# Layer-1 neighbourhood attention: score matmuls over the full partition range, with zero-padded per-head queries prepared on GpSimd

A Trainium2 kernel in raw Bass, reviewed for correctness before it was run.

## The reference

~~~python
import jax, jax.numpy as jnp
from jax import lax
import numpy as np
D_MODEL = 1024
BATCH = 1
SEQ = 128
DEPTH = 2
DEC_BATCH = 1
DEC_SEQ = 512
PAST_LEN = 128
GRID_W = 64
N_MIXERS = 2
N_MLA_LAYERS = (DEPTH + 1) // 2
N_NAT_LAYERS = DEPTH // 2
MLA_HEADS = 16
MLA_NOPE_DIM = 64
MLA_ROPE_DIM = 32
MLA_V_DIM = 64
MLA_Q_LORA = 384
MLA_KV_LORA = 256
MLA_IN_DIM = MLA_Q_LORA + MLA_KV_LORA + MLA_ROPE_DIM
MLA_SCALE = (MLA_NOPE_DIM + MLA_ROPE_DIM) ** -0.5
ROPE_THETA = 10000.0
NAT_HEADS = 16
NAT_HEAD_DIM = D_MODEL // NAT_HEADS
NAT_SCALE = NAT_HEAD_DIM ** -0.5
WIN_H = 8
WIN_W = 16
Q_COLS = WIN_W
K_COLS = 2 * WIN_W
N_COL_BLOCKS = GRID_W // Q_COLS
N_EXPERTS = 16
N_GROUPS = 4
EXPERTS_PER_GROUP = N_EXPERTS // N_GROUPS
TOPK_GROUPS = 1
TOP_K = 2
D_EXPERT = 256
Q_BLOCK = 128
NORM_EPS = 1e-6
NEG_INF = -1e30
kernel_name = 'hybrid_mla_natten_grouped_moe_diffusion_step'
def rmsnorm(x, g):
    xf = x.astype(jnp.float32)
    xf = xf * lax.rsqrt(jnp.mean(xf * xf, axis=-1, keepdims=True) + NORM_EPS)
    return (xf * g.astype(jnp.float32)).astype(x.dtype)
def ada_modulation(cond, w, b):
    mod = jax.nn.silu(cond) @ w + b
    return [m[:, None, :] for m in jnp.split(mod, 6, axis=-1)]
def modulate(h, shift, scale):
    return h * (1.0 + scale) + shift
def axial_rope_angles(n_tokens):
    t = jnp.arange(n_tokens)
    row = (t // GRID_W).astype(jnp.float32)
    col = (t % GRID_W).astype(jnp.float32)
    n_freq = MLA_ROPE_DIM // 4
    inv_freq = ROPE_THETA ** (-jnp.arange(n_freq, dtype=jnp.float32) / n_freq)
    return row[:, None] * inv_freq, col[:, None] * inv_freq
def rotate_pairs(x, ang):
    x1, x2 = jnp.split(x, 2, axis=-1)
    cos = jnp.cos(ang).astype(x.dtype)
    sin = jnp.sin(ang).astype(x.dtype)
    return jnp.concatenate([x1 * cos - x2 * sin, x1 * sin + x2 * cos], axis=-1)
def apply_axial_rope(x, ang_row, ang_col):
    half = MLA_ROPE_DIM // 2
    return jnp.concatenate([rotate_pairs(x[..., :half], ang_row),
                            rotate_pairs(x[..., half:], ang_col)], axis=-1)
def blocked_attention(q, k, v, scale):
    B, S, H, Dk = q.shape
    nb = S // Q_BLOCK
    qb = jnp.moveaxis(q.reshape(B, nb, Q_BLOCK, H, Dk), 1, 0)
    def one_block(q_blk):
        s = jnp.einsum('bqhd,bkhd->bhqk', q_blk, k).astype(jnp.float32) * scale
        p = jax.nn.softmax(s, axis=-1).astype(v.dtype)
        return jnp.einsum('bhqk,bkhd->bqhd', p, v)
    out = lax.map(one_block, qb)
    return jnp.moveaxis(out, 0, 1).reshape(B, S, H, v.shape[-1])
def mla_compress(h, w_in, q_norm, w_uq, kv_norm):
    B, S, _ = h.shape
    lat = h @ w_in
    c_q = lat[..., :MLA_Q_LORA]
    c_kv = lat[..., MLA_Q_LORA:MLA_Q_LORA + MLA_KV_LORA]
    k_rope = lat[..., MLA_Q_LORA + MLA_KV_LORA:]
    q = (rmsnorm(c_q, q_norm) @ w_uq).reshape(B, S, MLA_HEADS, MLA_NOPE_DIM + MLA_ROPE_DIM)
    return q, rmsnorm(c_kv, kv_norm), k_rope
def mla_attend(q, c_kv, k_rope, w_ukv, w_o):
    B, S = q.shape[0], q.shape[1]
    T = c_kv.shape[1]
    kv = (c_kv @ w_ukv).reshape(B, T, MLA_HEADS, MLA_NOPE_DIM + MLA_V_DIM)
    k_nope, v = kv[..., :MLA_NOPE_DIM], kv[..., MLA_NOPE_DIM:]
    k = jnp.concatenate([k_nope, jnp.broadcast_to(k_rope[:, :, None, :], (B, T, MLA_HEADS, MLA_ROPE_DIM))], axis=-1)
    o = blocked_attention(q, k, v, MLA_SCALE)
    return o.reshape(B, S, MLA_HEADS * MLA_V_DIM) @ w_o
def nat_qkv(h, w_qkv):
    B, S, _ = h.shape
    q, k, v = jnp.split(h @ w_qkv, 3, axis=-1)
    shp = (B, S, NAT_HEADS, NAT_HEAD_DIM)
    return q.reshape(shp), k.reshape(shp), v.reshape(shp)
def neighbourhood_attention(q, k, v, k_ctx, v_ctx, rpb):
    B, S, H, Dh = q.shape
    rows = S // GRID_W
    kh = min(WIN_H, rows)
    r = np.arange(rows)
    row_idx = np.clip(r - kh // 2, 0, rows - kh)[:, None] + np.arange(kh)
    cb = np.arange(N_COL_BLOCKS)
    col_idx = np.clip(cb * Q_COLS - WIN_W // 2, 0, GRID_W - K_COLS)[:, None] + np.arange(K_COLS)
    q_col = cb[:, None] * Q_COLS + np.arange(Q_COLS)
    q_cs = np.clip(q_col - WIN_W // 2, 0, GRID_W - WIN_W)
    valid = (col_idx[:, None, :] >= q_cs[:, :, None]) & (col_idx[:, None, :] < q_cs[:, :, None] + WIN_W)
    d_row = row_idx - r[:, None] + (WIN_H - 1)
    d_col = np.clip(col_idx[:, None, :] - q_col[:, :, None] + (WIN_W - 1), 0, 2 * WIN_W - 2)
    bias = rpb.astype(jnp.float32)[:, d_row[:, None, None, :, None], d_col[None, :, :, None, :]]
    bias = jnp.where(valid[None, None, :, :, None, :], bias, NEG_INF)
    bias = bias.reshape(H, rows, N_COL_BLOCKS, Q_COLS, kh * K_COLS)
    qg = q.reshape(B, rows, N_COL_BLOCKS, Q_COLS, H, Dh)
    kg = k.reshape(B, rows, GRID_W, H, Dh)[:, row_idx][:, :, :, col_idx]
    vg = v.reshape(B, rows, GRID_W, H, Dh)[:, row_idx][:, :, :, col_idx]
    s_loc = jnp.einsum('brnqhd,brankhd->bhrnqak', qg, kg).astype(jnp.float32)
    s_loc = s_loc.reshape(B, H, rows, N_COL_BLOCKS, Q_COLS, kh * K_COLS) * NAT_SCALE + bias
    s_ctx = jnp.einsum('brnqhd,bchd->bhrnqc', qg, k_ctx).astype(jnp.float32) * NAT_SCALE
    p = jax.nn.softmax(jnp.concatenate([s_loc, s_ctx], axis=-1), axis=-1).astype(v.dtype)
    n_loc = kh * K_COLS
    p_loc = p[..., :n_loc].reshape(B, H, rows, N_COL_BLOCKS, Q_COLS, kh, K_COLS)
    p_ctx = p[..., n_loc:]
    o = (jnp.einsum('bhrnqak,brankhd->brnqhd', p_loc, vg)
         + jnp.einsum('bhrnqc,bchd->brnqhd', p_ctx, v_ctx))
    return o.reshape(B, S, H * Dh)
def grouped_moe(h, w_router, router_bias, w_gate, w_up, w_down):
    shp = h.shape
    t = h.reshape(-1, shp[-1])
    T = t.shape[0]
    scores = jax.nn.sigmoid((t @ w_router).astype(jnp.float32))
    biased = scores + router_bias.astype(jnp.float32)
    grp = biased.reshape(T, N_GROUPS, EXPERTS_PER_GROUP)
    group_score = jnp.sum(lax.top_k(grp, 2)[0], axis=-1)
    _, top_group = lax.top_k(group_score, TOPK_GROUPS)
    group_mask = jnp.sum(jax.nn.one_hot(top_group, N_GROUPS, dtype=jnp.float32), axis=1)
    expert_mask = jnp.repeat(group_mask, EXPERTS_PER_GROUP, axis=-1) > 0
    _, top_e = lax.top_k(jnp.where(expert_mask, biased, NEG_INF), TOP_K)
    w_sel = jnp.take_along_axis(scores, top_e, axis=-1)
    w_sel = w_sel / jnp.sum(w_sel, axis=-1, keepdims=True)
    gates = jnp.sum(jax.nn.one_hot(top_e, N_EXPERTS, dtype=jnp.float32) * w_sel[..., None], axis=1)
    act = jax.nn.silu(jnp.einsum('td,edf->tef', t, w_gate)) * jnp.einsum('td,edf->tef', t, w_up)
    act = act * gates.astype(act.dtype)[..., None]
    return jnp.einsum('tef,efd->td', act, w_down).reshape(shp)
def setup_inputs(seed: int = 0) -> dict:
    key = jax.random.key(seed)
    ks = jax.random.split(key, 27)
    nrm = jax.random.normal
    f32 = jnp.float32
    D = D_MODEL
    return {
        'x_prompt': nrm(ks[0], (BATCH, SEQ, D), f32),
        'x_sample': nrm(ks[1], (DEC_BATCH, DEC_SEQ, D), f32),
        'cache_mla_ckv': nrm(ks[2], (DEC_BATCH, N_MLA_LAYERS, PAST_LEN, MLA_KV_LORA), f32),
        'cache_mla_krope': nrm(ks[3], (DEC_BATCH, N_MLA_LAYERS, PAST_LEN, MLA_ROPE_DIM), f32),
        'cache_nat_k': nrm(ks[4], (DEC_BATCH, N_NAT_LAYERS, PAST_LEN, NAT_HEADS, NAT_HEAD_DIM), f32),
        'cache_nat_v': nrm(ks[5], (DEC_BATCH, N_NAT_LAYERS, PAST_LEN, NAT_HEADS, NAT_HEAD_DIM), f32),
        'c': nrm(ks[6], (DEC_BATCH, D), f32),
        'c_ctx': nrm(ks[7], (D,), f32),
        'w_ada': nrm(ks[8], (DEPTH, D, 6 * D), f32) * (0.5 * D ** -0.5),
        'b_ada': nrm(ks[9], (DEPTH, 6 * D), f32) * 0.02,
        'norm_mix': 1.0 + 0.02 * nrm(ks[10], (DEPTH, D), f32),
        'norm_ffn': 1.0 + 0.02 * nrm(ks[11], (DEPTH, D), f32),
        'norm_final': 1.0 + 0.02 * nrm(ks[12], (D,), f32),
        'mla_w_in': nrm(ks[13], (N_MLA_LAYERS, D, MLA_IN_DIM), f32) * D ** -0.5,
        'mla_q_norm': 1.0 + 0.02 * nrm(ks[14], (N_MLA_LAYERS, MLA_Q_LORA), f32),
        'mla_w_uq': nrm(ks[15], (N_MLA_LAYERS, MLA_Q_LORA, MLA_HEADS * (MLA_NOPE_DIM + MLA_ROPE_DIM)), f32) * MLA_Q_LORA ** -0.5,
        'mla_kv_norm': 1.0 + 0.02 * nrm(ks[16], (N_MLA_LAYERS, MLA_KV_LORA), f32),
        'mla_w_ukv': nrm(ks[17], (N_MLA_LAYERS, MLA_KV_LORA, MLA_HEADS * (MLA_NOPE_DIM + MLA_V_DIM)), f32) * MLA_KV_LORA ** -0.5,
        'mla_w_o': nrm(ks[18], (N_MLA_LAYERS, MLA_HEADS * MLA_V_DIM, D), f32) * (MLA_HEADS * MLA_V_DIM) ** -0.5,
        'nat_w_qkv': nrm(ks[19], (N_NAT_LAYERS, D, 3 * D), f32) * D ** -0.5,
        'nat_rpb': nrm(ks[20], (N_NAT_LAYERS, NAT_HEADS, 2 * WIN_H - 1, 2 * WIN_W - 1), f32) * 0.1,
        'nat_w_o': nrm(ks[21], (N_NAT_LAYERS, D, D), f32) * D ** -0.5,
        'w_router': nrm(ks[22], (D, N_EXPERTS), f32) * D ** -0.5,
        'router_bias': nrm(ks[23], (N_EXPERTS,), f32) * 0.01,
        'moe_w_gate': nrm(ks[24], (DEPTH, N_EXPERTS, D, D_EXPERT), f32) * D ** -0.5,
        'moe_w_up': nrm(ks[25], (DEPTH, N_EXPERTS, D, D_EXPERT), f32) * D ** -0.5,
        'moe_w_down': nrm(ks[26], (DEPTH, N_EXPERTS, D_EXPERT, D), f32) * D_EXPERT ** -0.5,
    }
def reference(x_prompt, x_sample, cache_mla_ckv, cache_mla_krope, cache_nat_k, cache_nat_v,
              c, c_ctx, w_ada, b_ada, norm_mix, norm_ffn, norm_final,
              mla_w_in, mla_q_norm, mla_w_uq, mla_kv_norm, mla_w_ukv, mla_w_o,
              nat_w_qkv, nat_rpb, nat_w_o, w_router, router_bias,
              moe_w_gate, moe_w_up, moe_w_down):
    B, S, D = x_prompt.shape
    n_lat = x_sample.shape[1]
    ang_row, ang_col = axial_rope_angles(n_lat)
    xc, xs = x_prompt, x_sample
    new_ckv, new_krope, new_k, new_v = [], [], [], []
    for layer in range(DEPTH):
        sh_a_c, sc_a_c, g_a_c, sh_f_c, sc_f_c, g_f_c = ada_modulation(c_ctx[None, :], w_ada[layer], b_ada[layer])
        sh_a_s, sc_a_s, g_a_s, sh_f_s, sc_f_s, g_f_s = ada_modulation(c, w_ada[layer], b_ada[layer])
        hc = modulate(rmsnorm(xc, norm_mix[layer]), sh_a_c, sc_a_c)
        hs = modulate(rmsnorm(xs, norm_mix[layer]), sh_a_s, sc_a_s)
        j = layer // N_MIXERS
        if layer % N_MIXERS == 0:
            q_c, ckv_c, kr_c = mla_compress(hc, mla_w_in[j], mla_q_norm[j], mla_w_uq[j], mla_kv_norm[j])
            out_c = mla_attend(q_c, ckv_c, kr_c, mla_w_ukv[j], mla_w_o[j])
            new_ckv.append(ckv_c)
            new_krope.append(kr_c)
            q_s, ckv_s, kr_s = mla_compress(hs, mla_w_in[j], mla_q_norm[j], mla_w_uq[j], mla_kv_norm[j])
            q_s = jnp.concatenate([q_s[..., :MLA_NOPE_DIM],
                                   apply_axial_rope(q_s[..., MLA_NOPE_DIM:], ang_row[:, None, :], ang_col[:, None, :])], axis=-1)
            kr_s = apply_axial_rope(kr_s, ang_row, ang_col)
            out_s = mla_attend(q_s,
                               jnp.concatenate([ckv_s, cache_mla_ckv[:, j]], axis=1),
                               jnp.concatenate([kr_s, cache_mla_krope[:, j]], axis=1),
                               mla_w_ukv[j], mla_w_o[j])
        else:
            q_c, k_c, v_c = nat_qkv(hc, nat_w_qkv[j])
            out_c = blocked_attention(q_c, k_c, v_c, NAT_SCALE).reshape(B, S, D) @ nat_w_o[j]
            new_k.append(k_c)
            new_v.append(v_c)
            q_s, k_s, v_s = nat_qkv(hs, nat_w_qkv[j])
            out_s = neighbourhood_attention(q_s, k_s, v_s, cache_nat_k[:, j], cache_nat_v[:, j], nat_rpb[j]) @ nat_w_o[j]
        xc = xc + g_a_c * out_c
        xs = xs + g_a_s * out_s
        hc = modulate(rmsnorm(xc, norm_ffn[layer]), sh_f_c, sc_f_c)
        hs = modulate(rmsnorm(xs, norm_ffn[layer]), sh_f_s, sc_f_s)
        xc = xc + g_f_c * grouped_moe(hc, w_router, router_bias, moe_w_gate[layer], moe_w_up[layer], moe_w_down[layer])
        xs = xs + g_f_s * grouped_moe(hs, w_router, router_bias, moe_w_gate[layer], moe_w_up[layer], moe_w_down[layer])
    y_prompt = rmsnorm(xc, norm_final)
    y_sample = rmsnorm(xs, norm_final)
    return (y_prompt, y_sample, jnp.stack(new_ckv, axis=1), jnp.stack(new_krope, axis=1),
            jnp.stack(new_k, axis=1), jnp.stack(new_v, axis=1))
_drawn_inputs = setup_inputs
def setup_inputs(seed=0):
    import zlib
    import numpy as np
    out = dict(_drawn_inputs(seed))
    spreads = {}
    factors = {'cache_mla_krope': 3.547,
     'norm_mix': 2.925,
     'norm_final': 8.266,
     'mla_q_norm': 6.083,
     'mla_kv_norm': 2.739,
     'nat_rpb': 6.993,
     'cache_nat_k': 8.0,
     'cache_nat_v': 8.0}
    for name, (base, spread) in spreads.items():
        noise = np.random.default_rng([zlib.crc32(name.encode()), seed]).standard_normal(out[name].shape)
        drawn = base * np.exp(spread * noise) if base else spread * noise
        out[name] = __import__('jax').numpy.asarray(drawn.astype(out[name].dtype))
    for name, factor in factors.items():
        out[name] = (out[name] * factor).astype(out[name].dtype)
    return out
~~~

## The kernel before

This version passed the check below.

Parts that the change does not touch are left out, as marked.

~~~python
from contextlib import ExitStack
import numpy as np
import concourse.bass as bass
from concourse import mybir
F32 = mybir.dt.float32
I32 = mybir.dt.int32
U32 = mybir.dt.uint32
ALU = mybir.AluOpType
ACT = mybir.ActivationFunctionType
AXX = mybir.AxisListType.X
P = 128
D = 1024
KD = D // P
NT = 5
CTX = 4
TOK = NT * P
DEPTH = 2
GRID_W, ROWS = 64, 8
H = 16
NOPE, ROPE, VD = 64, 32, 64
QD = NOPE + ROPE
QL, KVL = 384, 256
IN_DIM = QL + KVL + ROPE
MLA_SCALE = float(QD) ** -0.5
NAT_SCALE = 64.0 ** -0.5
E, G4, DE = 16, 4, 256
EPS = 1e-6
NEG = -1e30
LOCAL = 256
KEY0 = [0, 64, 192, 256]
VARIANT = [0, 1, 1, 2]
TOEP = 63
TSTART = [31, 23, 15]
TLEN = (TOEP - 15) * 8
XTILES = 9
MAXT = E + XTILES
SLOTS = (MAXT + 1) * P
NH = 768
MZ = 1340
C_ID, C_TRI, C_ONE = 0, 128, 256
C_MASK = 384
C_COS, C_SIN = 896, 960
C_TOK = 1024
# ... lines 44 to 46 left out
C_EPS = 1073
C_EVEN = 1074
NCONST = 1078
def constants():
# ... lines 51 to 54 left out
    c[:, C_ONE:C_ONE + P] = 1.0
    qc, kc = p // ROWS, np.arange(LOCAL) // ROWS
    for n, (q0, k0) in enumerate(((0, 0), (48, 32))):
        q, k = q0 + qc[:, None], k0 + kc[None, :]
        start = np.clip(q - 8, 0, GRID_W - 16)
        c[:, C_MASK + n * LOCAL:C_MASK + (n + 1) * LOCAL] = np.where((k >= start) & (k < start + 16), 0.0, -NEG)
    inv = (10000.0 ** (-np.arange(8, dtype=np.float32) / 8)).astype(np.float32)
    for t in range(4):
# ... lines 63 to 73 left out
def build(nc, a, o):
    with ExitStack() as ctx:
        def sem(name):
            return ctx.enter_context(nc.semaphore(name))
        def sb(name, n, parts=P, dt=F32):
            return ctx.enter_context(nc.sbuf_tensor(name, [parts, n], dt))
        const = sb("const", NCONST)
        X = sb("resid", NT * D)
        W = sb("weights", 3 * 4096)
        HT = sb("ht", KD * TOK)
        R = sb("rows", 6 * D)
        BIG = sb("big", 20480)
        vecT = sb("vecT", 16)
        condT = sb("condT", 16)
        modrow = sb("modrow", 512)[0:2, :]
        latG = sb("latG", QL + KVL)
        st = sb("stats", 160)
        rt = sb("route", 1340 + 96)
        rti = sb("slot_of", 2 * NT, P, U32)
        rtx = sb("tiles", 32, 1, I32)
        wrt = sb("wrouter", KD * E)
        info = sb("info", 8)
        PS = ctx.enter_context(nc.psum_tensor("PS", [P, 8 * 512], F32))
# ... lines 97 to 106 left out
            assert off + n <= 20480
            v = BIG[:, off:off + n]
            return v if k is None else v.rearrange("p (k n) -> p k n", k=k)
        def bank(b, n=512, at=0):
            return PS[:, b * 512 + at:b * 512 + at + n]
        hT = HT[:, :].rearrange("p (k t) -> p k t", k=KD)
        O = HT[:, :].rearrange("p (t n) -> p t n", t=NT)
        OT = big(0, 5120, KD)
        HB = [big(7296 + i * D, D) for i in range(NT)]
        tmpw = [big(13824 + i * 512, 512) for i in range(2)]
        lat = big(0, NT * IN_DIM, NT)
        q = big(0, 7680, NT)
        kn = big(7680, 6144, 6)
        mv = big(13824, 6144, 6)
        krw = big(19968, 192, 6)
        cqT = R[:, 0:1920].rearrange("p (k t) -> p k t", k=3)
        ckvT = R[:, 1920:3456].rearrange("p (k t) -> p k t", k=2)
        qTh = [R[:, i * 640:(i + 1) * 640] for i in range(2)]
        Pm = [R[:, 1280 + i * 640:1280 + (i + 1) * 640] for i in range(2)]
        PTm = [R[:, 2560 + i * 640:2560 + (i + 1) * 640] for i in range(2)]
        kTh = [R[:, 3840 + i * 768:3840 + (i + 1) * 768] for i in range(2)]
        ckc = R[:, 5376:5632]
        ropet = rt[:, 0:1024].rearrange("p (n h x i) -> p n h x i", n=4, h=H, x=2)
        qT = big(0, 5120, KD)
        kT = big(5120, 5120, KD)
        nv = big(10240, 5120, NT)
        nvs = big(15360, 3072, 3)
        kcr = big(15360, 1024)
        kout = big(16384, 1024)
        nvc = big(18432, 1024)
        kcT = big(19456, 1024, KD)
        biasb = [R[:, i * 1152:(i + 1) * 1152].rearrange("p (v k) -> p v k", v=3) for i in range(2)]
        Pn = [R[:, 2304 + i * 384:2304 + (i + 1) * 384] for i in range(2)]
        PTn = [R[:, 3072 + i * 384:3072 + (i + 1) * 384] for i in range(2)]
        gat = HB[0:2]
        gatT = big(11776, D, KD)
        sig = big(12800, DE)
        actv = big(13056, DE)
        actT = big(13312, DE, 2)
        yb = [big(13568 + i * D, D) for i in range(2)]
        cy = [[big(15616 + (2 * i + c) * D, D) for c in range(2)] for i in range(2)]
        vecs = big(7000, P)
        toep = BIG[0:H, 12416:12416 + 2 * ROWS * TOEP * ROWS].rearrange("h (v r d a) -> h v r d a", v=2, r=ROWS, a=ROWS)
        rpbs = BIG[0:H, 4500:4500 + 31 * 15].rearrange("h (d r) -> h d r", r=15)
        zero = big(3400, D)
        def ada_bias(i):
            return rt[0:2, 0:1024] if 6 <= i < 12 else BIG[0:2, 5632:6656]
        modD = nc.dram_tensor("modrows", [DEPTH, 2, 6 * D], F32).ap()
        toepD = nc.dram_tensor("toeplitz", [16, H, 2 * ROWS, TLEN], F32).ap()
        hD = [nc.dram_tensor(f"hrows{l}", [TOK, D], F32).ap() for l in range(DEPTH)]
        slotD = [nc.dram_tensor(f"slots{l}", [SLOTS, 2], F32).ap() for l in range(DEPTH)]
        yD = nc.dram_tensor("yrows", [MAXT * P, D], F32).ap()
        s_const, s_x, s_vec, s_par, s_ck = (sem(n) for n in ("const_in", "x_in", "vec_in", "gains_and_router_in", "mlacache_in"))
        s_zero, s_yz, s_toep, s_toepd, s_rpb = (sem(n) for n in (
            "zeroed", "scratch_zeroed", "toep_built", "toep_stored", "rpb_in"))
        s_vt, s_vc, s_cond, s_sg = (sem(n) for n in ("vec_transposed", "vec_copied", "cond_ready", "cond_sigmoid"))
        s_dve, s_pool, s_act = sem("dve_chain"), sem("pool_chain"), sem("act_chain")
        NORMS = ("m0", "f0", "m1", "f1", "fin")
        n_sd, n_rs, n_ha, n_h, n_hd, n_tr, n_ta, n_td = (sem(f"norm_{n}") for n in (
            "sqrt", "rstd", "scaled", "h_pool", "h_dve", "transposed", "hT_act", "hT_dve"))
        n_st = sem("norm_stored")
        STORED = ("f0", "f1", "fin")
        def stored(norm):
            return 16 * NT * (STORED.index(norm) + 1)
        def upto(norm, tiles):
            return NORMS.index(norm) * NT + tiles
        x_rdy = sem("x_ready")
        r_ab = sem("rows_in")
        r_g = sem("gates_in")
        m_mm, m_b, m_cp, m_st = (sem(f"ada_{n}") for n in ("products", "bias_in", "rows", "stored"))
        w_in = [[sem(f"w{g}_in{i}") for i in range(3)] for g in range(2)]
        w_used = [sem(f"w{g}_used") for g in range(2)]
        g_mm, g_ed = ({n: sem(f"{n}_{x}") for n in ("win", "uq", "wo0", "vproj", "wo1")} for x in ("done", "taken_dve"))
        g_ea = {n: sem(f"{n}_taken_act") for n in ("win", "uq", "vproj")}
        l_sd, l_rs, l_n, l_tr, l_ta, l_td, l_rope, l_qr, k_rt, k_rc = (sem(n) for n in (
            "lat_sqrt", "lat_rstd", "lat_normed", "lat_transposed", "lat_T_act", "lat_T_dve",
            "k_rope_ready", "q_rope_ready", "krope_transposed", "krope_copied"))
        ATT = (0, 1)
        a_u, a_f = [sem(f"att{l}_unit_filled") for l in ATT], [sem("att0_unit_free")]
        a_mx, a_ex, a_ri, a_pt, a_pe, a_pv, a_o, o_tr, o_ta, o_td = (sem(f"att_{n}") for n in (
            "max", "exp", "rinv", "pT", "pT_sbuf", "pv", "o", "oT", "oT_act", "oT_dve"))
        def tiles_(l, n):
            return l * H * NT + n
        b_in = [sem(f"bias_in{i}") for i in range(2)]
        b_ok = sem("bias_masked")
        qk_mm, qk_ea, qk_ed = sem("qkT_done"), sem("qkT_act"), sem("qkT_dve")
        kc_in, kc_tr, kc_ta, kc_td = sem("natcache_in"), sem("kcT_transposed"), sem("kcT_act"), sem("kcT_dve")
        ko_tr, ko_ca, ko_cd, ko_out = (sem(n) for n in ("kout_transposed", "kout_act", "kout_dve", "kout_stored"))
        vs_in = [sem(f"v_shifted{j}") for j in range(2)]
        rr_lg, rr_sg, rr_m, rr_cnt, rr_pos, rr_sc, rr_tab = (sem(n) for n in (
            "logits", "scores", "choice", "ranks", "positions", "slots_scattered", "tile_table"))
        e_gw, e_dw, e_inf, e_gt, e_gi, e_ys = ([[sem(f"moe{l}_{n}{i}") for i in range(2)] for l in range(DEPTH)] for n in (
            "gateup_in", "down_in", "tokens_in", "gates_in", "rows_in", "y_stored"))
        c_in = [sem(f"combine_in{i}") for i in range(2)]
        (e_tr, e_ta, e_td, e_gu, e_sg, e_ga, e_ac, e_at, e_ae, e_dn, e_ya, e_yd, e_end) = (
            [sem(f"moe{l}_{n}") for l in range(DEPTH)] for n in (
                "rowsT", "rowsT_act", "rowsT_dve", "gateup", "sigmoid", "silu", "acts", "actsT", "actsT_sbuf",
                "down", "y_act", "y_dve", "end"))
        s_out = sem("outputs")
        e_gate = sem("gather_may_start")
        GAP_ADA = 8
        LOADS = [[("ada", 0, j) for j in range(4)] + [("win", 0, 0), ("win", 0, 1), ("ada", 0, 4), ("ada", 0, 5)]
                 + [("uq", 0, 0), ("uq", 0, 1), ("ukv", 0, 0)] + [("ada", 0, j) for j in range(6, 12)]
                 + [("wo0", 0, 0), ("wo0", 0, 1)] + [("ada", 1, j) for j in range(GAP_ADA)],
                 [("ada", 1, j) for j in range(GAP_ADA, 12)] + [("qkv", 0, j) for j in range(6)] + [("wo1", 0, 0), ("wo1", 0, 1)]]
        def ada_bank(i):
            return 6 + i % 2 if i < 6 else 7 if i < 12 else 4 + i % (2 if i < 20 else 4)
        def source(what, l, j):
            return a["ada"][l, j] if what == "ada" else a["ukv"] if what == "ukv" else a[what][j]
        def w_wait(eng, what, l=0, j=0):
            g = 0 if (what, l, j) in LOADS[0] else 1
            n = LOADS[g].index((what, l, j))
            eng.wait_ge(w_in[g][n % 3], 16 * (n // 3 + 1))
            return n % 3
        UNITS = [("K", 0), ("Q", 0)]
        for h in range(H):
            nxt = h + 1 < H
            UNITS += [("S", h, 0), ("S", h, 1)] + [("K", h + 1)] * nxt + [("S", h, 2)] + [("Q", h + 1)] * nxt
            UNITS += [("S", h, 3), ("S", h, 4)]
        AT = {u: i for i, u in enumerate(UNITS)}
        NS = H * NT
        block = ctx.enter_context(nc.Block())
        @block.sync
        def _(sp):
# ... lines 231 to 255 left out
            for n in range(len(LOADS[0])):
                static_load(0, n)
                if n == 7:
                    sp.wait_ge(s_toep, 1)
                    for qc in range(16):
                        sp.dma_start(toepD[qc], toep[:, :, :, 15 - qc:TOEP - qc, :].rearrange("h v r d a -> h (v r) (d a)")).then_inc(s_toepd, 16)
                if n == 1:
                    for t in range(NT):
# ... lines 264 to 301 left out
        def _(pool):
# ... lines 303 to 321 left out
            pool.memset(zero, 0.0).then_inc(s_zero, 1)
            pool.dma_start(latG[:, 0:QL], bass.AP(a["qnorm"].tensor, 0, [[0, P], [1, QL]])).then_inc(s_par, 16)
            pool.dma_start(latG[:, QL:QL + KVL], bass.AP(a["kvnorm"].tensor, 0, [[0, P], [1, KVL]])).then_inc(s_par, 16)
            pool.dma_start(rt[:, 1320:1320 + E], bass.AP(a["rbias"].tensor, 0, [[0, P], [1, E]])).then_inc(s_par, 16)
            pool.dma_start(wrt[:, :], a["wr"]).then_inc(s_par, 16)
            pool.dma_start(ckc, a["ckv"]).then_inc(s_ck, 16)
# ... lines 328 to 333 left out
            for k in range(E + 1, MAXT):
                pool.dma_start(yD[k * P:(k + 1) * P, :], zero).then_inc(s_yz, 16)
            pool.wait_ge(s_toepd, 16 * 16)
            pool.dma_start(krw[:, 4, :], a["krope"]).then_inc(s_ck, 16)
            pool.wait_ge(g_ea["win"], 5)
# ... lines 339 to 351 left out
            def halves(v, nh):
                return v.rearrange("p (h x f i) -> p h x f i", h=nh, x=2, f=2)
            for t in range(4):
                link(rotate(halves(lat[:, t, QL + KVL:IN_DIM], 1), halves(krw[:, t, :], 1), t, 1))
            pool.tensor_copy(krw[:, 5, :], lat[:, CTX, QL + KVL:IN_DIM]).then_inc(l_rope, 1)
            pool.wait_ge(l_n, 10)
            pool.dma_start(o["ckv"], lat[:, CTX, QL:QL + KVL]).then_inc(s_out, 16)
            pool.wait_ge(s_out, 32)
            pool.nop().then_inc(l_qr, 1)
            pool.wait_ge(g_ea["uq"], 10)
            pool.wait_ge(g_ed["uq"], 10)
            for t in range(4):
                v = q[:, t, :].rearrange("p (h n) -> p h n", h=H)[:, :, NOPE:QD].rearrange("p h (x f i) -> p h x f i", x=2, f=2)
                link(rotate(v, v, t, H))
            pool.nop().then_inc(l_qr, 1)
            def combine_gathers(l, nxt):
                for t in range(NT):
                    if t >= 2:
                        pool.wait_ge(x_rdy, upto(nxt, t - 1) - NT)
                    for c in range(2):
                        n = 2 * t + c
                        pool.indirect_dma_start(cy[t % 2][c], None, yD, bass.IndirectOffsetOnAxis(ap=rti[:, n:n + 1], axis=0)).then_inc(c_in[t % 2], 16)
            def attention_1():
                add_shift("m1")
                pool.wait_ge(x_rdy, upto("m1", NT) - NT)
                gates_in("m1", 1, 16)
                pool.dma_start(nvc, a["natv"]).then_inc(kc_in, 16)
                pool.dma_start(kcr, a["natk"]).then_inc(kc_in, 16)
                pool.wait_ge(n_h, upto("m1", NT))
                pool.wait_ge(n_hd, upto("m1", NT))
                for i in range(2):
                    link(pool.memset(biasb[i][:, :, LOCAL:], 0.0))
                def bias_tiles(h):
                    b = biasb[h % 2]
                    if h >= 2:
                        pool.wait_ge(a_mx, tiles_(1, NT * (h - 1)))
                    for v in range(3):
                        off = (h * 2 + (v == 1)) * ROWS * TLEN + (TSTART[v] - 15) * ROWS
                        src = bass.AP(toepD.tensor, off, [[H * 2 * ROWS * TLEN, 16], [TLEN, ROWS], [1, LOCAL]])
                        pool.dma_start(b[:, v, 0:LOCAL], src).then_inc(b_in[h % 2], 16)
                    pool.wait_ge(b_in[h % 2], 48 * (h // 2 + 1))
                    for n, v in enumerate((0, 2)):
                        mask = const[:, C_MASK + n * LOCAL:C_MASK + (n + 1) * LOCAL]
                        pool.tensor_tensor(b[:, v, 0:LOCAL], b[:, v, 0:LOCAL], mask, ALU.add).then_inc(b_ok, 1)
                pool.wait_ge(s_toepd, 16 * 16)
                bias_tiles(0)
                bias_tiles(1)
                pool.wait_ge(ko_ca, 1)
                pool.wait_ge(ko_cd, 1)
                pool.dma_start(o["k"], kout).then_inc(ko_out, 16)
                pool.wait_ge(ko_out, 16)
                for j in range(2):
                    pool.wait_ge(g_ea["vproj"], (3, 5)[j])
                    pool.wait_ge(g_ed["vproj"], (2, 5)[j])
                    cols = slice(j * 512, (j + 1) * 512)
                    for i in range(3):
                        pool.dma_start(nvs[0:64, i, cols], nv[64:128, i, cols]).then_inc(vs_in[j], 16)
                        pool.dma_start(nvs[64:128, i, cols], nv[0:64, i + 1, cols]).then_inc(vs_in[j], 16)
                pool.dma_start(o["v"], nv[:, CTX, :]).then_inc(s_out, 16)
                for h in range(2, H):
                    bias_tiles(h)
            pay = rt[:, 1290:1310]
            for l in range(DEPTH):
                if l == 1:
                    attention_1()
                s = f"f{l}"
                pool.wait_ge(o_tr, KD * l + KD)
                pool.wait_ge(m_st, 16 * 12 * (l + 1))
                if l == 0:
                    gates_in("m0", 0, 16)
                rows_in(s, l, 24)
                add_shift(s)
                pool.wait_ge(x_rdy, upto(s, NT) - NT)
                gates_in(s, l, 40)
                pool.wait_ge(n_st, stored(s))
                pool.wait_ge(s_yz, 16 * (2 + XTILES - 1))
                pool.wait_ge(rr_pos, l + 1)
                for t in range(NT):
                    for c in range(2):
                        n = 2 * t + c
                        pool.indirect_dma_start(slotD[l], bass.IndirectOffsetOnAxis(ap=rti[:, n:n + 1], axis=0),
                                                pay[:, 2 * n:2 * n + 2], None).then_inc(rr_sc, 16)
                pool.wait_ge(rr_sc, 160 * (l + 1))
                pool.wait_ge(rr_tab, l + 1)
                pairs = pool.value_load(rtx[0:1, 31:32], min_val=8, max_val=12)
                def tokens_in(rows, par):
                    pool.dma_start(info[:, 2 * par:2 * par + 2], slotD[l][rows, :]).then_inc(e_inf[l][par], 16)
                def gates_of(rows, par):
                    pool.dma_start(info[:, 4 + 2 * par:6 + 2 * par], slotD[l][rows, :]).then_inc(e_gt[l][par], 16)
                def rows_of(par):
                    pool.indirect_dma_start(gat[par], None, hD[l], bass.IndirectOffsetOnAxis(
                        ap=info[:, 2 * par:2 * par + 1].bitcast(U32), axis=0)).then_inc(e_gi[l][par], 16)
                for k in range(2):
                    tokens_in(slice(k * P, (k + 1) * P), k)
                for k in range(2):
                    pool.wait_ge(e_inf[l][k], 16)
                    rows_of(k)
                for k in range(2):
                    gates_of(slice(k * P, (k + 1) * P), k)
                with pool.Fori(0, pairs) as i:
                    for j in range(2):
                        rows = bass.ds(i * (2 * P) + (2 + j) * P, P)
                        pool.wait_ge(e_gi[l][j], i * 16 + 16)
                        pool.nop().then_inc(e_gate, 1)
                        tokens_in(rows, j)
                        pool.wait_ge(e_inf[l][j], i * 16 + 32)
                        pool.wait_ge(e_tr[l], i * 2 + (1 + j))
# ... lines 459 to 461 left out
                        pool.nop().then_inc(e_gate, 1)
                        gates_of(rows, j)
                if l == 0:
                    pool.wait_ge(m_st, 16 * 16)
# ... lines 466 to 475 left out
        def _(pe):
# ... lines 477 to 493 left out
            def norm_transposes(s):
                for t in range(NT):
# ... lines 496 to 503 left out
                    if s[0] == "f":
# ... lines 505 to 511 left out
                        ins.then_inc(rr_lg, 1)
            def gemm_unit(name, u, n, ks, lhs, rhs, done=None):
                if u >= 2:
                    pe.wait_ge(g_ea[name] if u % 2 == 0 else g_ed[name], u // 2)
                for k in range(ks):
                    ins = pe.matmul(bank(4 + u % 2, n), lhs(k), rhs(k), start=(k == 0), stop=(k == ks - 1))
                ins.then_inc(g_mm[name], 1)
            pe.wait_ge(s_const, 16)
# ... lines 520 to 593 left out
            for i, u in enumerate(UNITS):
# ... lines 595 to 606 left out
                else:
                    t, s = u[2], h * NT + u[2]
                    if t == 0:
                        pe.wait_ge(a_f[0], max(AT["Q", h], AT["K", h]) + 1)
                    lhs = qTh[h % 2][0:QD, t * P:(t + 1) * P]
                    if t < CTX:
                        pe.matmul(bank(b), lhs, kTh[h % 2][0:QD, 0:512], start=True, stop=True)
                        ins = pe.matmul(bank(b + 1, P), lhs, kTh[h % 2][0:QD, 512:640], start=True, stop=True)
                    else:
                        ins = pe.matmul(bank(b, P), lhs, kTh[h % 2][0:QD, 640:768], start=True, stop=True)
                    ins.then_inc(a_u[0], 1)
                    if s >= 1:
# ... lines 619 to 650 left out
            def routing(l):
                pe.wait_ge(rr_m, l + 1)
                M = rt[:, MZ:MZ + 96]
                pe.matmul(bank(7, 96), ones, M, start=True, stop=False)
                for n in range(2, NT + 1):
                    pe.matmul(bank(7, 96 - n * E, n * E), ones, M[:, E:96 - (n - 1) * E], start=False, stop=False)
                ins = pe.matmul(bank(7, 80), tri, M[:, E:96], start=False, stop=True)
                ins.then_inc(rr_cnt, 1)
            def moe(l):
# ... lines 660 to 725 left out
            for u in range(16):
                if u % 4 == 0:
                    w = w_(w_wait(pe, "qkv", 0, u // 4), KD, 512)
                if u == 1:
                    pe.wait_ge(kc_ta, 1)
                    pe.wait_ge(kc_td, 1)
                if u >= 2:
                    pe.wait_ge(qk_ea if u % 2 == 0 else qk_ed, u // 2)
                b = (2, 0)[u % 2]
                m = u % 4
                for n0, n1, bb in ((0, 512, b), (512, 640, b + 1)):
                    for k in range(KD):
                        ins = pe.matmul(bank(bb, n1 - n0), w[:, k, m * P:(m + 1) * P], hT[:, k, n0:n1], start=(k == 0), stop=(k == KD - 1))
                ins.then_inc(qk_mm, 1)
                if u % 4 == 3:
                    pe.wait_ge(qk_mm, u + 1)
                    pe.nop().then_inc(w_used[1], 1)
            for j in range(2):
                w = w_(w_wait(pe, "qkv", 0, 4 + j), KD, 512)
                for t in range(NT):
                    gemm_unit("vproj", j * NT + t, 512, KD, lambda k: hT[:, k, t * P:(t + 1) * P], lambda k: w[:, k, :])
                    if (j, t) == (0, 1):
                        pe.wait_ge(qk_ea, 8)
                        pe.wait_ge(qk_ed, 8)
                        for c in range(KD):
                            ins = transpose(bank(0, P, c * P), kT[:, c, 512:640])
                        ins.then_inc(ko_tr, 1)
                pe.wait_ge(g_mm["vproj"], (j + 1) * NT)
                pe.nop().then_inc(w_used[1], 1)
            def nat_scores(s):
                h, t = divmod(s, NT)
                if s >= 4:
                    pe.wait_ge(a_mx, tiles_(1, s - 3))
                    pe.wait_ge(a_ex, tiles_(1, s - 3))
                r, hp = (h % 2) * 64, h // 2
                lhs = qT[r:r + 64, hp, t * P:(t + 1) * P]
                if t < CTX:
                    pe.matmul(bank(s % 4, LOCAL), lhs, kT[r:r + 64, hp, KEY0[t]:KEY0[t] + LOCAL], start=True, stop=True)
                    ins = pe.matmul(bank(s % 4, P, LOCAL), lhs, kcT[r:r + 64, hp, :], start=True, stop=True)
                else:
                    ins = pe.matmul(bank(s % 4, P), lhs, kT[r:r + 64, hp, 512:640], start=True, stop=True)
                ins.then_inc(a_u[1], 1)
            def nat_pT(s):
                pe.wait_ge(a_ex, tiles_(1, s + 1))
                if s >= 2:
                    pe.wait_ge(a_pe, tiles_(1, s - 1))
                for c in range(3 if s % NT < CTX else 1):
                    ins = transpose(bank(4 + s % 2, P, c * P), Pn[s % 2][:, c * P:(c + 1) * P])
                ins.then_inc(a_pt, 1)
            def nat_pv(s):
                h, t = divmod(s, NT)
                pe.wait_ge(a_pe, tiles_(1, s + 1))
                if s >= 2:
                    pe.wait_ge(a_o, tiles_(1, s - 1))
                cols = slice(h * VD, (h + 1) * VD)
                cache = nvc[:, cols]
                vals = [[nv[:, 0, cols], nv[:, 1, cols], cache], [nvs[:, 0, cols], nvs[:, 1, cols], cache],
                        [nvs[:, 1, cols], nvs[:, 2, cols], cache], [nv[:, 2, cols], nv[:, 3, cols], cache], [nv[:, 4, cols]]][t]
                for c, v in enumerate(vals):
                    ins = pe.matmul(bank(6 + s % 2, VD), PTn[s % 2][:, c * P:(c + 1) * P], v, start=(c == 0), stop=(c == len(vals) - 1))
                ins.then_inc(a_pv, 1)
            pe.wait_ge(ko_ca, 1)
            pe.wait_ge(ko_cd, 1)
            pe.wait_ge(g_ea["vproj"], 5)
            pe.wait_ge(g_ed["vproj"], 5)
            for s in range(NS + 3):
                if s < NS:
                    nat_scores(s)
                if s in (3, 3 + NS // 2):
                    pe.wait_ge(vs_in[s // (NS // 2)], 96)
                if 2 <= s < NS + 2:
                    nat_pT(s - 2)
                if s >= 3:
# ... lines 799 to 804 left out
        def _(act):
# ... lines 806 to 810 left out
            def norm(s):
                i = NORMS.index(s)
                ss, sd = (st[:, n + 5 * i:n + 5 * i + 5] for n in (0, 25))
                for t in range(NT + 2):
# ... lines 815 to 821 left out
                    if t >= 2:
                        rows = slice((t - 2) * P, (t - 1) * P)
                        if s == "fin":
                            act.wait_ge(n_ha, upto(s, t - 1))
                            act.dma_start(o["y"][rows, :], HB[t - 2]).then_inc(n_st, 16)
                            continue
                        act.wait_ge(n_tr, upto(s, t - 1))
                        act.activation(hT[:, 0:4, rows], bank(2 * (t % 2)).rearrange("p (c n) -> p c n", c=4), ACT.Copy).then_inc(n_ta, 1)
                        if s[0] == "f":
                            act.dma_start(hD[int(s[1])][rows, :], HB[t - 2]).then_inc(n_st, 16)
                if s == "fin":
                    act.wait_ge(n_st, stored(s))
# ... lines 834 to 859 left out
            for u in range(0, 20, 2):
                act.wait_ge(g_mm["uq"], u + 1)
                n, t = divmod(u, NT)
                act.activation(q[:, t, n * 384:(n + 1) * 384], bank(4, 384), ACT.Copy, scale=MLA_SCALE).then_inc(g_ea["uq"], 1)
            act.wait_ge(s_toepd, 16 * 16)
            for u in range(0, 24, 2):
                act.wait_ge(g_mm["uq"], 20 + u + 1)
# ... lines 867 to 903 left out
            def scores(l):
                act.wait_ge(rr_lg, NT * (l + 1))
                act.activation(rt[:, 0:80], bank(6, 80), ACT.Sigmoid).then_inc(rr_sg, 1)
            def moe(l):
                def rows_T(ready):
                    act.wait_ge(e_tr[l], ready)
                    act.activation(gatT[:, 0:4, :], bank(3).rearrange("p (c n) -> p c n", c=4), ACT.Copy).then_inc(e_ta[l], 1)
                def sigmoid(ready, free):
# ... lines 912 to 914 left out
                    act.activation(sig, bank(0, DE), ACT.Sigmoid).then_inc(e_sg[l], 1)
                def y_out(ready, par, free, rows):
                    act.wait_ge(e_dn[l], ready)
                    act.wait_ge(e_ys[l][par], free)
                    act.activation(yb[par][:, 0:512], bank(1), ACT.Copy).then_inc(e_ya[l], 1)
                    act.wait_ge(e_ya[l], ready + 1)
                    act.wait_ge(e_yd[l], ready + 1)
                    act.dma_start(yD[rows, :], yb[par]).then_inc(e_ys[l][par], 16)
                act.nop().then_inc(e_ya[l], 1)
                for p in range(2):
# ... lines 925 to 941 left out
            act.wait_ge(kc_tr, 1)
            act.activation(kcT[:, 0:4, :], bank(0).rearrange("p (c n) -> p c n", c=4), ACT.Copy).then_inc(kc_ta, 1)
            for u in range(0, 16, 2):
                if u == 8:
                    act.wait_ge(m_cp, 24)
                act.wait_ge(qk_mm, u + 1)
                dst = qT[:, u, :] if u < 8 else kT[:, u - 8, :]
                act.activation(dst, bank(2, 640), ACT.Copy, scale=-NAT_SCALE if u < 8 else 1.0).then_inc(qk_ea, 1)
            def v_out(u):
                act.wait_ge(g_mm["vproj"], u + 1)
# ... lines 952 to 980 left out
        def _(dve):
# ... lines 982 to 1041 left out
            for t in range(NT):
                for (c0, c1), i in (((0, QL), 90), ((QL, QL + KVL), 95)):
                    dve.scalar_tensor_tensor(out=lat[:, t, c0:c1], in0=lat[:, t, c0:c1], scalar=st[:, i + t:i + t + 1],
                                             in1=latG[:, c0:c1], op0=ALU.mult, op1=ALU.mult).then_inc(l_n, 1)
            ada_rows(4)
            ada_rows(5)
# ... lines 1048 to 1053 left out
            for u in range(1, 20, 2):
                dve.wait_ge(g_mm["uq"], u + 1)
                n, t = divmod(u, NT)
                dve.tensor_scalar(q[:, t, n * 384:(n + 1) * 384], bank(5, 384), MLA_SCALE, None, ALU.mult).then_inc(g_ed["uq"], 1)
            dve.wait_ge(s_toepd, 16 * 16)
            for u in range(1, 24, 2):
                dve.wait_ge(g_mm["uq"], 20 + u + 1)
# ... lines 1061 to 1074 left out
            for s in range(NS + 1):
                if s < NS:
# ... lines 1077 to 1079 left out
                    if s >= 4:
                        dve.wait_ge(a_ex, tiles_(0, s - 3))
                    dve.tensor_reduce(st[:, 100 + s % 4:101 + s % 4], bank(2 * (i % 2), n), AXX, ALU.max, negate=True).then_inc(a_mx, 1)
                if s >= 1:
                    n = 640 if (s - 1) % NT < CTX else P
# ... lines 1085 to 1104 left out
            def routing(l):
                def v3(at, n=80, t=NT):
                    return rt[:, at:at + n].rearrange("p (t e) -> p t e", t=t)
                sc, bi, ms, ky, tm = (v3(c) for c in (0, 80, 160, 240, 560))
                oh = [v3(320), v3(400)]
                M, pos = v3(MZ + E), v3(640)
                gg = [rt[:, 720 + 20 * i:740 + 20 * i].rearrange("p (t g) -> p t g", t=NT) for i in range(10)]
                sm = [rt[:, 920 + 5 * i:925 + 5 * i] for i in range(12)]
                cs, ext, pf, pg, base = (rt[:, 1000 + 16 * i:1016 + 16 * i] for i in range(5))
                tx, cmp_, pay = rt[0:1, 1100:1132], rt[0:1, 1140:1284], rt[:, 1290:1310]
                def over(v, n):
                    return v.unsqueeze(2).to_broadcast([P, NT, n])
# ... lines 1117 to 1120 left out
                def first_max(dst, v, n, mx, kmin, key):
                    reduce(mx, v, ALU.max)
                    link(tt(key, v, over(mx, n), ALU.is_equal))
                    link(dve.scalar_tensor_tensor(out=key, in0=key, scalar=-64.0, in1=iota(C_I16, n), op0=ALU.mult, op1=ALU.add))
# ... lines 1125 to 1127 left out
                dve.wait_ge(s_par, 64)
                link(tt(bi, sc, rt[:, 1320:1336].unsqueeze(1).to_broadcast([P, NT, E]), ALU.add))
                b4 = rt[:, 80:160].rearrange("p (t g j) -> p t g j", t=NT, g=G4)
                b = [b4[:, :, :, j] for j in range(4)]
                link(tt(gg[0], b[0], b[1], ALU.max))
                link(tt(gg[1], b[0], b[1], ALU.min))
                link(tt(gg[2], b[2], b[3], ALU.max))
                link(tt(gg[3], b[2], b[3], ALU.min))
                link(tt(gg[4], gg[0], gg[2], ALU.max))
                link(tt(gg[5], gg[0], gg[2], ALU.min))
                link(tt(gg[6], gg[1], gg[3], ALU.max))
                link(tt(gg[5], gg[5], gg[6], ALU.max))
                link(tt(gg[4], gg[4], gg[5], ALU.add))
                first_max(gg[8], gg[4], G4, sm[0], sm[1], gg[7])
                gm = rt[:, 880:900].rearrange("p (t g) -> p t g", t=NT).unsqueeze(3).to_broadcast([P, NT, G4, 4])
                m4 = rt[:, 160:240].rearrange("p (t g j) -> p t g j", t=NT, g=G4)
                link(tt(m4, b4, gm, ALU.mult))
                link(dve.tensor_scalar(gg[9], gg[8], 1.0, -NEG, ALU.subtract, ALU.mult))
                g9 = rt[:, 900:920].rearrange("p (t g) -> p t g", t=NT).unsqueeze(3).to_broadcast([P, NT, G4, 4])
                link(tt(m4, m4, g9, ALU.add))
                for c in range(2):
                    first_max(oh[c], ms, E, sm[2], sm[3], ky)
                    if c == 0:
                        link(dve.scalar_tensor_tensor(out=ms, in0=oh[0], scalar=3 * NEG, in1=ms, op0=ALU.mult, op1=ALU.add))
                link(dve.memset(rt[:, MZ:MZ + E], 0.0))
                tt(M, oh[0], oh[1], ALU.add).then_inc(rr_m, 1)
                for c in range(2):
# ... lines 1155 to 1158 left out
                p4 = pay.rearrange("p (t c w) -> p t c w", t=NT, c=2)
                pu = rt[:, 1290:1310].bitcast(U32).rearrange("p (t c w) -> p t c w", t=NT, c=2)
                for c in range(2):
                    link(tt(p4[:, :, c, 1], sm[4 + c], sm[7], ALU.mult))
# ... lines 1163 to 1256 left out
            dve.wait_ge(kc_tr, 1)
            dve.tensor_copy(kcT[:, 4:8, :], bank(1).rearrange("p (c n) -> p c n", c=4)).then_inc(kc_td, 1)
            for u in range(1, 16, 2):
                dve.wait_ge(qk_mm, u + 1)
                if u < 8:
                    dve.tensor_scalar(qT[:, u, :], bank(0, 640), -NAT_SCALE, None, ALU.mult).then_inc(qk_ed, 1)
                else:
                    dve.tensor_copy(kT[:, u - 8, :], bank(0, 640)).then_inc(qk_ed, 1)
            def v_out(u):
                dve.wait_ge(g_mm["vproj"], u + 1)
# ... lines 1267 to 1273 left out
            for s in range(NS + 2):
                if s < NS:
# ... lines 1276 to 1280 left out
                    if t < CTX:
                        if s >= 2:
                            dve.wait_ge(a_pt, tiles_(1, s - 1))
                        if t == 0:
                            dve.wait_ge(b_in[h % 2], 48 * (h // 2 + 1))
                            dve.wait_ge(b_ok, 2 * (h + 1))
                        dve.tensor_tensor_reduce(out=Pn[s % 2], in0=bank(s % 4, 384), in1=biasb[h % 2][:, VARIANT[t], :], scale=1.0,
                                                 scalar=-3 * NEG, op0=ALU.add, op1=ALU.min, accum_out=neg).then_inc(a_mx, 1)
# ... lines 1289 to 1301 left out
def kernel(**inputs):
# ... lines 1303 to 1344 left out
    ins = {n[3:]: nc.dram_tensor(n, v.shape, F32, kind="ExternalInput").ap() for n, v in arrays.items()}
    outs = {n: nc.dram_tensor(f"out_{n}", s, F32, kind="ExternalOutput").ap() for n, s in (
        ("y", (TOK, D)), ("ckv", (P, KVL)), ("krope", (P, ROPE)), ("k", (P, D)), ("v", (P, D)))}
    build(nc, ins, outs)
    r = run(nc, [arrays], core_ids=[0]).results[0]
# ... lines 1350 to 1354 left out
~~~

## The change

Each layer-1 score matmul used a 64-row slice of `qT`, `kT` and `kcT`. This version has GpSimd copy one head's queries into the matching 64 rows of a double-buffered 128-row tile, `qz`, whose other 64 rows stay zero. TensorE then multiplies that tile by all 128 rows of the head pair's keys, and the zero rows cancel the other head. The two buffers reuse `rt` and `latG`, which are idle during this phase, and a new semaphore `q_ok` hands each head to TensorE.

~~~diff
--- before.py
+++ after.py
@@ -135,8 +135,9 @@
         kout = big(16384, 1024)
         nvc = big(18432, 1024)
         kcT = big(19456, 1024, KD)
         biasb = [R[:, i * 1152:(i + 1) * 1152].rearrange("p (v k) -> p v k", v=3) for i in range(2)]
+        qz = [rt[:, 0:TOK], latG[:, 0:TOK]]
         Pn = [R[:, 2304 + i * 384:2304 + (i + 1) * 384] for i in range(2)]
         PTn = [R[:, 3072 + i * 384:3072 + (i + 1) * 384] for i in range(2)]
         gat = HB[0:2]
         gatT = big(11776, D, KD)
@@ -188,8 +189,9 @@
         def tiles_(l, n):
             return l * H * NT + n
         b_in = [sem(f"bias_in{i}") for i in range(2)]
         b_ok = sem("bias_masked")
+        q_ok = sem("head_queries")
         qk_mm, qk_ea, qk_ed = sem("qkT_done"), sem("qkT_act"), sem("qkT_dve")
         kc_in, kc_tr, kc_ta, kc_td = sem("natcache_in"), sem("kcT_transposed"), sem("kcT_act"), sem("kcT_dve")
         ko_tr, ko_ca, ko_cd, ko_out = (sem(n) for n in ("kout_transposed", "kout_act", "kout_dve", "kout_stored"))
         vs_in = [sem(f"v_shifted{j}") for j in range(2)]
@@ -380,8 +382,15 @@
                 pool.wait_ge(n_h, upto("m1", NT))
                 pool.wait_ge(n_hd, upto("m1", NT))
                 for i in range(2):
                     link(pool.memset(biasb[i][:, :, LOCAL:], 0.0))
+                    link(pool.memset(qz[i][64 - 64 * i:128 - 64 * i, :], 0.0))
+                pool.wait_ge(s_toepd, 16 * 16)
+                def queries(h):
+                    rows = slice(h % 2 * 64, h % 2 * 64 + 64)
+                    pool.wait_ge(b_ok, 2 * max(h + 1, 2))
+                    pool.tensor_copy(qz[h % 2][rows, :], qT[rows, h // 2, :]).then_inc(q_ok, 1)
+                    pool.wait_ge(q_ok, h + 1)
                 def bias_tiles(h):
                     b = biasb[h % 2]
                     if h >= 2:
                         pool.wait_ge(a_mx, tiles_(1, NT * (h - 1)))
@@ -392,11 +401,14 @@
                     pool.wait_ge(b_in[h % 2], 48 * (h // 2 + 1))
                     for n, v in enumerate((0, 2)):
                         mask = const[:, C_MASK + n * LOCAL:C_MASK + (n + 1) * LOCAL]
                         pool.tensor_tensor(b[:, v, 0:LOCAL], b[:, v, 0:LOCAL], mask, ALU.add).then_inc(b_ok, 1)
-                pool.wait_ge(s_toepd, 16 * 16)
-                bias_tiles(0)
-                bias_tiles(1)
+                for h in range(2):
+                    bias_tiles(h)
+                pool.wait_ge(qk_ea, 4)
+                pool.wait_ge(qk_ed, 4)
+                for h in range(2):
+                    queries(h)
                 pool.wait_ge(ko_ca, 1)
                 pool.wait_ge(ko_cd, 1)
                 pool.dma_start(o["k"], kout).then_inc(ko_out, 16)
                 pool.wait_ge(ko_out, 16)
@@ -409,8 +421,9 @@
                         pool.dma_start(nvs[64:128, i, cols], nv[0:64, i + 1, cols]).then_inc(vs_in[j], 16)
                 pool.dma_start(o["v"], nv[:, CTX, :]).then_inc(s_out, 16)
                 for h in range(2, H):
                     bias_tiles(h)
+                    queries(h)
             pay = rt[:, 1290:1310]
             for l in range(DEPTH):
                 if l == 1:
                     attention_1()
@@ -756,15 +769,17 @@
                 h, t = divmod(s, NT)
                 if s >= 4:
                     pe.wait_ge(a_mx, tiles_(1, s - 3))
                     pe.wait_ge(a_ex, tiles_(1, s - 3))
-                r, hp = (h % 2) * 64, h // 2
-                lhs = qT[r:r + 64, hp, t * P:(t + 1) * P]
+                hp = h // 2
+                lhs = qz[h % 2][:, t * P:(t + 1) * P]
+                if t == 0:
+                    pe.wait_ge(q_ok, h + 1)
                 if t < CTX:
-                    pe.matmul(bank(s % 4, LOCAL), lhs, kT[r:r + 64, hp, KEY0[t]:KEY0[t] + LOCAL], start=True, stop=True)
-                    ins = pe.matmul(bank(s % 4, P, LOCAL), lhs, kcT[r:r + 64, hp, :], start=True, stop=True)
+                    pe.matmul(bank(s % 4, LOCAL), lhs, kT[:, hp, KEY0[t]:KEY0[t] + LOCAL], start=True, stop=True)
+                    ins = pe.matmul(bank(s % 4, P, LOCAL), lhs, kcT[:, hp, :], start=True, stop=True)
                 else:
-                    ins = pe.matmul(bank(s % 4, P), lhs, kT[r:r + 64, hp, 512:640], start=True, stop=True)
+                    ins = pe.matmul(bank(s % 4, P), lhs, kT[:, hp, 512:640], start=True, stop=True)
                 ins.then_inc(a_u[1], 1)
             def nat_pT(s):
                 pe.wait_ge(a_ex, tiles_(1, s + 1))
                 if s >= 2:
~~~

## The check

The check is the build for the chip, then a run in the instruction-level simulator with its race detector on. The run must end, and the outputs must be finite and agree with the reference within bounds. The ways it can end:

A. it passes
B. a data race: two accesses to the same memory (SBUF, PSUM or DRAM) that nothing orders, a PSUM bank conflict among them
C. a semaphore race: a wait that different increments can meet, or an increment or clear that is not ordered with a wait and can change what the wait sees
D. deadlock or hang: instructions wait on each other for ever, whether the build finds the cycle, the simulator stops, or the run times out
E. NaN or inf turns up in an output or on the way
F. wrong values: finite, but they differ from the reference by more than the check allows
G. a read of memory that was never written or still holds another tile's data, or an access out of bounds
H. the build refuses the kernel: no space, an operand or instruction that the hardware rules do not allow, or a check of the builder such as low-precision accumulation
I. the chip stops the program with an error

## The review, before the run

**Reused storage, the first risk.** `qz[0]` is `rt[:, 0:640]` and `qz[1]` is all of `latG`, which is 384 + 256 = 640 columns wide.
- `latG` is read by the layer-0 latent scaling on VectorE. That work raises `l_n` ten times, and GpSimd has already executed `pool.wait_ge(l_n, 10)`. No later use appears.
- `rt` columns 0 to 639 hold routing(0) scratch. GpSimd has passed `rr_pos`, `rr_tab` and the `x_rdy` waits for m1 before the memsets.
- `ada_bias` uses `rt` only for `6 <= i < 12`, which is layer 0. Layer-1 indices start at 12 and go to BIG.
- The payload (1290), router bias (1320) and `MZ` (1340) lie above column 640.
- The next writer is ACT `scores(1)`, behind `rr_lg`, which TensorE raises after all attention matmuls.

**Zero halves.** Buffer 0 clears rows 64:128 and buffer 1 clears rows 0:64. `queries(h)` writes rows `h % 2 * 64` onward, the complementary half, so the zeros survive all 16 heads. All 128 × 640 elements are written before use. The memsets are linked, and the later `q_ok` increment carries them to TensorE.

**Copy source.** For `u < 8`, ACT writes even chunks of `qT` and VectorE odd ones, four each. `qk_ea >= 4` and `qk_ed >= 4` therefore cover every query chunk. `OT` later overlays `qT`, but its transposes follow score matmuls that waited on `q_ok`, so GpSimd has finished reading.

**Overwriting a live query tile.** `queries(h)` for h >= 2 follows `bias_tiles(h)`, which waits `a_mx >= 80 + 5(h-1)`. That count means every tile of head h-2 has been reduced, so its matmuls are complete. For h=2 the value is 85, after tiles 0 to 4. TensorE waits `q_ok >= h+1` at `t == 0`; only GpSimd increments it, once per head, and GpSimd waits for each copy.

**`b_ok` waits.** Two increments come per head. Heads 0 and 1 wait for 4 after both bias calls, and head h waits for 2(h+1). Each target has been issued by then, so GpSimd cannot block itself.

**Deadlock.** The first two copies need only the first half of the qk units. The old GpSimd stream already stopped at `ko_ca`, which lies behind all qk units, so no new cycle appears. Next, TensorE stops at `nat_scores(5h)`. It has already run `nat_pT(5h-3)`, whose `a_ex` wait implies `a_mx` of at least 80 + 5h - 2. GpSimd needs only 80 + 5h - 5, so it proceeds. At s=10 TensorE needs `q_ok` 3, GpSimd needs `a_mx` 85, and at least 88 is there. The `vs_in[0]` wait at s=3 is fed by DMAs queued after heads 0 and 1 alone, so `q_ok` 3 does not gate them.

**Keys and shapes.** The left side is now [128, 128] and the right [128, 256] or [128, 128]. Both halves of `kT` and `kcT` were already written in full and waited for. Banks, output columns and start flags are unchanged.

**Numerics.** The added products are zero times finite keys, so the sums do not change materially. The query scale `-NAT_SCALE` is already in `qT`.

**Hardware rules.** The GpSimd copy is SBUF to SBUF, fp32, and input and output share their start partition. There is no PSUM operand, which the Trainium skill's PSUM page forbids GpSimd. One semaphore takes the count from 154 to 155; that is below the 256 per core that the skill's overview gives. No SBUF is added.

**Least trusted place:** the reuse of `rt` as `qz[0]`, because parts of the routing code and of the layer-1 VectorE code are not shown. What is visible orders both sides. The order given by `a_mx` also rests on an unshown `a_u[1]` wait that the old PSUM reads needed too.

Chances: A 91%, B 3%, C 1%, D 2%, E 0.5%, F 1%, G 0.5%, H 0.8%, I 0.2%.

Forecast: A

## The result

The version passed the check.

## An earlier try

An earlier version of this change failed with a data race:

~~~text
RaceCondition: Serialization hazard (Pool instruction with Q7 core 4 reading SBUF partitions 64-79 then Pool instruction with Q7 core 0 reading SBUF partitions 64-79): the earlier instruction is Pool instruction #197 and engine Pool is only synchronized with Pool instructions through #187 when the current instruction issues; two Q7 cores both reading, or both writing, the same 16 SBUF partitions at the same time can corrupt data and hang the Pool engine (seen on trn2 hardware). Make the Pool engine wait for the earlier instruction's completion before it issues the current one.
Earlier instruction:
I-772 :  PL TensorTensor out=[dt.float32@rows_set+1920:[[6144, 128], [1, 256]]] in=[dt.float32@rows_set+1920:[[6144, 128], [1, 256]], dt.float32@const_set+640:[[1078, 128], [1, 256]]] op=AluOpType.add  update:S[bias_masked]++1
Current instruction:
I-776 :  PL TensorCopy out=[dt.float32@latG_set+40960:[[640, 64], [1, 640]]] in=[dt.float32@big_set+1310720:[[20480, 64], [1, 640]]]  update:S[head_queries]++1
~~~

From that version to this one:

~~~diff
--- before.py
+++ after.py
@@ -381,19 +381,21 @@
                 pool.dma_start(kcr, a["natk"]).then_inc(kc_in, 16)
                 pool.wait_ge(n_h, upto("m1", NT))
                 pool.wait_ge(n_hd, upto("m1", NT))
                 for i in range(2):
                     link(pool.memset(biasb[i][:, :, LOCAL:], 0.0))
                     link(pool.memset(qz[i][64 - 64 * i:128 - 64 * i, :], 0.0))
                 pool.wait_ge(s_toepd, 16 * 16)
                 def queries(h):
                     rows = slice(h % 2 * 64, h % 2 * 64 + 64)
+                    pool.wait_ge(b_ok, 2 * max(h + 1, 2))
                     pool.tensor_copy(qz[h % 2][rows, :], qT[rows, h // 2, :]).then_inc(q_ok, 1)
+                    pool.wait_ge(q_ok, h + 1)
                 def bias_tiles(h):
                     b = biasb[h % 2]
                     if h >= 2:
                         pool.wait_ge(a_mx, tiles_(1, NT * (h - 1)))
                     for v in range(3):
                         off = (h * 2 + (v == 1)) * ROWS * TLEN + (TSTART[v] - 15) * ROWS
                         src = bass.AP(toepD.tensor, off, [[H * 2 * ROWS * TLEN, 16], [TLEN, ROWS], [1, LOCAL]])
                         pool.dma_start(b[:, v, 0:LOCAL], src).then_inc(b_in[h % 2], 16)
                     pool.wait_ge(b_in[h % 2], 48 * (h // 2 + 1))
~~~

## Which parts matter

Each of these was run through the same check:

- the change without its part at lines 396 to 398 (from `pool.wait_ge(s_toepd, 16 * 16)`) of the kernel before: deadlocked ("DeadlockException: Deadlock detected! / simulate(): machine quiescent with 50 timeline(s) still parked — deadlock: /   core 0 I-315: parked on SemWait { wait: SyncWait { sync_type: semaphore, id: 140, ant_name: Some("w1_used"), wait_mode: sem_ge_imm, wait_value: Some(11), wait_reg: None }, receive_overhead_ns: 0 }")
- the change without its part at lines 760 to 766 (from `r, hp = (h % 2) * 64, h // 2`) of the kernel before: failed with a data race ("RaceCondition: Single-core race (core 0) / WRITE(big) without proper synchronization with prior op READ(big) which is Pool instruction #297, but this WRITE is only synchronized with Pool instructions through #296. / Prior Instruction I-940 :  PL TensorCopy wait:S[bias_masked]>=32 out=[dt.float32@latG_set+40960:[[640, 64], [1, 640]]] in=[dt.float32@big_set+1315200:[[20480, 64], [1, 640]]]  update:S[head_queries]++1")

## Why

The change adds a GpSimd copy per head and a semaphore, `q_ok`. Its risks are order within GpSimd, order between GpSimd and TensorE, and reused storage. The failing runs bear on the first two.

**GpSimd against GpSimd.** The earlier try had the copy without either self-wait, and it failed. The offsets in the message identify the pair. `rows_set+1920` is 1152 + 2·384, so I-772 is the second mask add of head 1, over 128 partitions. `latG_set+40960` is 64·640, so I-776 is the copy of head 1 into rows 64 to 127.

By the message, core 4 handles partitions 64-79 in the add, while core 0 handles them in the copy. Those rows of a 64-row instruction that starts at row 64 therefore go to another core than the same rows of a full-height one. Program order on Pool did not count as order between them; Pool was synchronized only through #187.

`pool.wait_ge(b_ok, 2 * max(h + 1, 2))` supplies that order. For heads 0 and 1 it waits for 4, which is both heads' adds; later it waits for 2(h+1), all adds so far.

`pool.wait_ge(q_ok, h + 1)` covers the opposite direction, from an odd head's copy to the next head's full-height add. The `a_mx` wait in `bias_tiles(h)` reaches only head h-2, so it does not cover the copy of head h-1. The two waits were added together; dropping only one was not run.

**Copy before score matmul.** TensorE waits `pe.wait_ge(q_ok, h + 1)` at `t == 0`. The run that kept the old lines 396 to 398 lost the first two `queries` calls and deadlocked.

In code order, TensorE then stands at `nat_scores(0)`, needing `q_ok` 1. GpSimd stands in `bias_tiles(2)`, before `queries(2)`, needing `a_mx` 85. That count needs layer-1 reductions, and they need score matmuls. This cycle is read from the code. The single printed waiter, on `w1_used` at 11, fits a stop before the first `wo1` slab is used.

In the passing version `queries(0)` and `queries(1)` run ahead of any layer-1 `a_mx` wait.

**Reading `qT` before BIG is overwritten.** In the run that kept the old score matmuls, nothing outside GpSimd waited for `q_ok`. The race named the copy that waits for `bias_masked` at 32, which is head 15, reading chunk 7 of `qT` (1315200 = 64·20480 + 7·640). A later write to `big` was ordered only through Pool #296, one instruction short. The writer is not printed; `OT`, which has the same address as `qT`, is the likely one.

TensorE's `q_ok` wait thus does two jobs: it proves `qz` is filled, and it carries the end of the `qT` read to later writers.

**Overwriting a query buffer.** `queries(h)` follows `bias_tiles(h)`, whose wait is 80 + 5(h-1). All five tiles of head h-2 have then been reduced, so their matmuls have ended. Calling `queries(h)` first would wait for `b_ok` 2(h+1) with only 2h issued, and GpSimd would hang. That was not run.

**Numbers.** `64 - 64 * i` clears rows 64 to 127 of buffer 0 and 0 to 63 of buffer 1; each copy fills the other half. The other head's keys meet zeros. Clearing the wrong half would leave unwritten or stale rows in the product; not run.

**Not settled.** No run isolates the reuse of `rt` and `latG`, or the `qk_ea` and `qk_ed` waits at 4. The pass supports them as written.

## On a chip

The Trainium skill's GPSIMD page says consecutive Pool instructions are no barrier between the Q7 cores, and that stale reads were measured on trn2. The hazard here is the one in the tool message: two cores both reading, or both writing, the same 16 partitions at once can corrupt data and hang the Pool engine, which the message says was seen on trn2 hardware. The two self-waits keep the adds and the copies apart. Nothing shown says whether the full-height matmuls save time on a chip after the added copies and waits.

## The review in hindsight

The forecast was right. Its most useful steps were "GpSimd waits for each copy" and "`OT` later overlays `qT`, but its transposes follow score matmuls that waited on `q_ok`". The run with the old matmuls fits the second, though its writer is not printed: without that wait, the last copy's read of `qT` races a write to `big`. Its slack count, 88 against 85 at head 2, also holds.

There is one real gap. The review examined the `b_ok` wait only for self-blocking ("Each target has been issued by then, so GpSimd cannot block itself") and never asked what it protects. It protects against the one fault the earlier try hit. The code invites the question: full-height mask adds and 64-row copies that start at row 64 alternate on one engine, and both self-waits would be pointless if program order sufficed.

Its least trusted place, the reuse of `rt`, was isolated by no run; the pass alone supports it.

## What to carry to other kernels

When Pool instructions with different start partitions or heights follow each other, even with another Pool instruction between them, check which cores touch which partitions. When a new copy takes over reading a buffer, make sure the later writers of that buffer are ordered after the copy; here the consumer's wait on the copy's semaphore carried that order.
